# A change to a kernel

A Trainium2 kernel in raw Bass. Each change is traced through the code before it is run; then its result is given, and at the end why.

## The inputs

From the reference program:

~~~python
D_MODEL = 1024
BATCH = 1
SEQ = 256
DEPTH = 2
DEC_BATCH = 8
DEC_SEQ = 1
PAST_LEN = 2048
PAGE_SIZE = 128
N_EVEN = (DEPTH + 1) // 2
N_ODD = DEPTH // 2
GLA_HEADS = 4
GLA_DV = D_MODEL // 2 // GLA_HEADS
GLA_DK = GLA_DV // 2
GLA_KW = GLA_HEADS * GLA_DK
GLA_VW = GLA_HEADS * GLA_DV
GLA_GATE_RANK = 16
GLA_TAU = 16.0
GLA_CHUNK = 16
CONV_CH = D_MODEL // 2
CONV_WIDTH = 31
IN0_SIZES = (GLA_KW, GLA_KW, GLA_VW, GLA_VW, GLA_GATE_RANK, 2 * CONV_CH)
IN0_WIDTH = sum(IN0_SIZES)
MIX0_WIDTH = GLA_VW + CONV_CH
POOL_WINDOWS = (2, 4, 8, 16)
POOL_GROUPS = len(POOL_WINDOWS)
POOL_GC = D_MODEL // POOL_GROUPS
POOL_BUF = max(POOL_WINDOWS) - 1
MOE_GROUPS = 4
MOE_EXPERTS = 4
MOE_TOPK = 2
MOE_FF = 512
ALPHA = (2 * DEPTH) ** 0.25
BETA = (8 * DEPTH) ** -0.25
LN_EPS = 1e-5
kernel_name = "hybrid_gla_conformer_pool_hmoe_step"
~~~

The reference program's inputs, by name, type and shape:

~~~text
x_prompt: float32 [1, 256, 1024]
x_sample: float32 [8, 1, 1024]
state_gla: float32 [1, 8, 4, 64, 128]
state_conv: float32 [1, 8, 30, 512]
state_pool: float32 [1, 8, 15, 1024]
c_prompt: float32 [1, 1024]
c_sample: float32 [8, 1024]
w_ada: float32 [2, 2, 1024, 3072]
b_ada: float32 [2, 2, 3072]
ln_g: float32 [2, 2, 1024]
ln_b: float32 [2, 2, 1024]
w_in_even: float32 [1, 1024, 2576]
w_a2: float32 [1, 16, 256]
b_a: float32 [1, 256]
gla_norm_g: float32 [1, 512]
conv_w: float32 [1, 31, 512]
conv_b: float32 [1, 512]
conv_ln_g: float32 [1, 512]
conv_ln_b: float32 [1, 512]
w_out_even: float32 [1, 1024, 1024]
w_grp_pool: float32 [1, 4, 256, 256]
pool_scale: float32 [1, 1024]
w_out_odd: float32 [1, 1024, 1024]
w_coarse: float32 [2, 1024, 4]
b_coarse: float32 [2, 4]
w_fine: float32 [2, 4, 1024, 4]
b_fine: float32 [2, 4, 4]
w_gate: float32 [2, 4, 4, 1024, 512]
w_up: float32 [2, 4, 4, 1024, 512]
w_down: float32 [2, 4, 4, 512, 1024]
~~~

## The kernel

This version passes the check below. Parts that the changes do not touch are left out, as marked.

~~~python
from contextlib import ExitStack
import numpy as np
import concourse.bass as bass
from concourse import mybir
F32 = mybir.dt.float32
I32 = mybir.dt.int32
BF16 = mybir.dt.bfloat16
ALU = mybir.AluOpType
ACT = mybir.ActivationFunctionType
AX_X = mybir.AxisListType.X
P = 128
D = 1024
KD = D // P
SEQ = 256
NS = 8
T = SEQ + NS
TT = 3
HEADS, DK, DV = 4, 64, 128
TAPS = 31
HIST = TAPS - 1
CC = 4
PBUF = 15
WINDOWS = (2, 4, 8, 16)
EXPERTS = 16
FF = 512
KF = FF // P
C = 32
MAXCH = EXPERTS + (2 * T) // C + 1
STEPS = (T + C - 1) // C
ALPHA = (2 * 2) ** 0.25
EPS = 1e-5
TAU = 16.0
LEVELS = 7
RAMP = 16
NONE = 8192.0
FAR = 1e30
ADA_UNITS, ADA_FRONT = 6, 4
PIECES = [(0, 0, 4), (0, 4, 6), (1, 0, 4), (1, 4, 6), (2, 0, 3), (2, 3, 4), (2, 4, 6), (3, 0, 4), (3, 4, 6)]
V_LNG, V_LNB, V_BA, V_GN, V_CB, V_CLG, V_CLB, V_PS, V_CW = 96, 128, 160, 162, 166, 170, 174, 178, 186
V_ALL = V_CW + TAPS * CC
K_ID, K_ONE, K_TRI = 0, 128, 256
K_MASK = 384
K_TOKENS = K_MASK + LEVELS * 128
K_SLOT = K_TOKENS + SEQ + 4 * NS
K_BASE = K_SLOT + C
K_NCH = K_BASE + MAXCH + 2
K_TOK = K_NCH + STEPS
K_RCNT = K_TOK + TT
K_SELB = K_RCNT + 4 * RAMP
K_SELP = K_SELB + NS * DK
K_SELC = K_SELP + 4 * NS
K_VALID = K_SELC + 2 * NS
K_DESC = K_VALID + TT
K_HEAD = K_DESC + 4
K_NONE = K_HEAD + 7
K_ALL = K_NONE + TT
NSLOT = 9
RING = 6
LATE0 = 3200
SETS = [[(4, 5, 0), (6, 7, 8), (1, 2, 3)], [(6, 7, 8), (0, 1, 2), (3, 4, 5)]]
# ... lines 61 to 73 left out
PLAN = load_plan()
SLOT = dict(PLAN)
SET_FILLS = [[1, 1], [2 + EXPERTS // 3, 1 + EXPERTS // 3]]
FILL = {n: [s for m, s in PLAN[:i + 1] if len(m) == 2].count(SLOT[n]) for i, (n, _) in enumerate(PLAN)}
ORDER = [n for n, _ in PLAN]
def last_held(name):
    return [n for n in ORDER[:ORDER.index(name)] if SLOT[n] == SLOT[name]][-1:]
# ... lines 81 to 117 left out
    def __init__(self, eng, sem):
        self.eng, self.sem, self.value, self.done = eng, sem, {}, []
    def __call__(self, ins, signal=None):
        s = self.sem if signal is None else signal
        ins.then_inc(s, 1)
        self.value[s.name] = self.value.get(s.name, 0) + 1
        self.done.append((s, self.value[s.name]))
        return ins
    def sync(self, back=0):
        if len(self.done) > back:
            self.eng.wait_ge(*self.done[-1 - back])
def build(nc, I, O):
    with ExitStack() as ctx:
        def sb(name, shape, dt=F32):
            return ctx.enter_context(nc.sbuf_tensor(name, shape, dt))
        def sem(name):
            return ctx.enter_context(nc.semaphore(name))
# ... lines 135 to 139 left out
        htm = sb("htm", [P, TT, D])
# ... lines 141 to 155 left out
        used = [0]
        def part(cols, restart=None):
            if restart is not None:
                used[0] = restart
            a = used[0]
            used[0] += cols
            assert used[0] <= 9152, used[0]
            return work[:, a:a + cols]
# ... lines 164 to 174 left out
        qt = af[:, 0:4 * SEQ].rearrange("p (a t) -> p a t", a=2)
        kt = htm[:, 2, :].rearrange("p (a t) -> p a t", a=2)
        att = t2f[:, 0:HEADS * 3 * P].rearrange("p (h b t) -> p h b t", h=HEADS, b=3)
        kltm = t2f[:, HEADS * (SEQ + P):HEADS * (SEQ + 2 * P)].rearrange("p (a n) -> p a n", a=4)
        vtm = af[:, 0:2 * FF].rearrange("p (a n) -> p a n", a=2)
        vstm = af[:, 2 * FF:3 * FF]
        cs = af[:, 0:2 * D].rearrange("p (a n) -> p a n", a=2)
        conv_prod = part(2 * FF).rearrange("p (a n) -> p a n", a=2)
        wrep = part(FF)
        alr = stat[:, :]
        asmp = part(2 * NS).rearrange("p (a t) -> p a t", a=2)
# ... lines 186 to 188 left out
        TAPPED = len(tapped)
        SHARED = [(c, j) for c in (1, 3) for j in range(TAPS)] + [(2, j) for j in range(TAPS - 4, TAPS)]
        NSHARED = len(SHARED)
# ... lines 192 to 195 left out
        walr = t2f[:, 1536 + SEQ:1536 + SEQ + KD * 16].rearrange("p (k n) -> p k n", k=KD)
        state = htm[:, 0:2, :].rearrange("p a (b n) -> p (a b) n", n=2 * DV)
        PW = 16 + SEQ
        pa = part(KD * PW, 0).rearrange("p (k t) -> p k t", k=KD)
        pb = part(KD * PW).rearrange("p (k t) -> p k t", k=KD)
        wgrp = part(4 * 2 * SEQ).rearrange("p (g c n) -> p g c n", g=4, c=2)
        pbuf = part(D)
        psmp = part(KD * NS).rearrange("p (k b) -> p k b", k=KD)
        prow = htm[:, 2, :]
        silu = part(P, 0)
        hid = part(P)
        hidt = part(P)
        ysb = part(2 * P)
        sct = part(SEQ + 4 * NS)
        smp = part(P)
        gath = part(2 * P)
        hgc = part(2 * P)
        both = part(2 * TT * C).rearrange("p (i t c) -> p i t c", i=2, t=TT)
        pk = part(TT * C).rearrange("p (t c) -> p t c", t=TT)
        NCH = MAXCH + 1
        hot_r = t1f[:, 0:2 * TT * C].rearrange("p (i t c) -> p i t c", i=2, t=TT)
        hot_b = t1f[:, 256:256 + 2 * TT * NCH].rearrange("p (i t c) -> p i t c", i=2, t=TT)
        hot_c = t1f[:, 512:512 + 4 * TT * NCH].rearrange("p (i t b c) -> p i t b c", i=2, t=TT, b=2)
        past = t1f[:, 1024:1024 + 2 * TT * (NCH + 1)].rearrange("p (i t c) -> p i t c", i=2, t=TT)
        over = t1f[:, 1280:1280 + EXPERTS * STEPS].rearrange("p (e j) -> p e j", j=STEPS)
# ... lines 221 to 239 left out
        assert used[0] <= LATE0
        outb = htm
        tab = [sb(f"chunk_table{l}", [P, EXPERTS + 1], I32) for l in range(2)]
        bounds = [sb(f"expert_bounds{l}", [P, 6], I32) for l in range(2)]
        onef = sb("onef", [P, EXPERTS])
        epsb = sb("epsb", [P, 1])
        rowsA = t2f[:, 0:3 * P].rearrange("p (a n) -> p a n", a=3)
        ident = con[:, K_ID:K_ID + P]
        ones = con[:, K_ONE:K_ONE + P]
        tri = con[:, K_TRI:K_TRI + P]
        tokens = con[:, K_TOKENS:K_TOKENS + SEQ + 4 * NS]
        banks = ctx.enter_context(nc.psum_tensor("bank", [P, 8, 512], F32))
        bank = [banks[:, i, :] for i in range(8)]
        ASIDE = (12, 13, 14, 22, 23)
        def ada_bank(i):
            if i in ASIDE:
                return bank[7][:, 2 * P:]
            return bank[7 if i < 2 * ADA_UNITS else 3]
        def ada_rows_bank(i):
            return bank[6 if i <= 2 * ADA_UNITS or i == 22 else 2]
        fold = cT[:, 9 * KD:9 * KD + 18].rearrange("p (h w) -> p h w", h=2)
        GFIN, ROUTE = bank[0][:, 0:2 * DV], bank[6][:, 256:512]
        RANKS = bank[0][:, 0:64]
        POOLED = bank[6][:, 0:KD * NS]
        LN_SUM, LN_VAR = [bank[i][:, 0:T] for i in (4, 0, 0, 0)], [bank[i][:, 0:T] for i in (5, 1, 1, 1)]
        GU, HT, TABS = bank[0][:, 0:2 * P], bank[0][:, 2 * P:3 * P], bank[0][:, 3 * P:4 * P]
        GATH, Y, TURN = bank[1][:, 0:2 * P], bank[1][:, 2 * P:4 * P], bank[7][:, 0:2 * P]
        SUM = [bank[2 + i // 2][:, SEQ * (i % 2):SEQ * (i % 2 + 1)] for i in range(KD)]
        SAMPLES, SAMPLES_T = bank[6][:, 0:DK], bank[6][:, P:2 * P]
        MEAN_PART, VAR_PART = ([bank[i][:, 0:T] for i in n] for n in ((5, 0, 1, 0), (0, 4, 4, 4)))
        LOGITS, LOGITS_S = [bank[i][0:20, 0:SEQ] for i in (0, 4)], [bank[i][0:20, 0:NS] for i in (1, 5)]
        ACT_TILES = 6
        GROUPS = (3, 0, 1, 2)
        GROUP_TILES = [2 * g + c for g in GROUPS for c in range(2)]
        s_con, s_rows, s_x, s_c, s_small, s_state, s_hist = map(sem, (
            "constants_in", "vectors_in", "x_in", "c_in", "small_in", "state_in", "history_in"))
# ... lines 276 to 280 left out
        FINAL_AFFINE = {n: I[n].rearrange("l s d -> (l s) d")[3:4, :] for n in ("ln_g", "ln_b")}
        XT = [banks[:, 0:2, :], banks[:, 2:4, :], banks[0:NS, 6:8, :]]
# ... lines 283 to 292 left out
        def E(name):
            if name not in ev:
                ev[name] = sem(name)
            return ev[name]
        def unit_free(eng, name):
            for n in last_held(name):
                if n[0] == "ada":
                    eng.wait_ge(E("ada_units"), n[1] + 1)
                elif n[0] == "in":
                    eng.wait_ge(E("z_done"), Z_TILES.index((n[1], 3)) + 1)
                else:
                    eng.wait_ge(E(n[0] + "_done"), 4 * (n[1] + 1))
        def unit_ready(pe, name):
            pe.wait_ge(unit_in[SLOT[name]], 16 * FILL[name])
        def held(s):
            return ring[:, s, :] if s < RING else late[:, s - RING, :]
        def slot(name, m):
            return held(SLOT[name]).rearrange("p (k n) -> p k n", k=m)
        def bcast(ap, shape):
            return ap.broadcast_to(shape)
        w_in = I["w_in_even"][0]
        zcols = {"q": 0, "k": 256, "v": 512, "g": 1024, "alr": 1536, "ua": 1552, "ug": 2064}
        def ksplit(ap):
            return ap.rearrange("(k p) n -> p k n", p=P)
        def ada_slice(i):
            s, n = divmod(i, ADA_UNITS)
            return ksplit(I["w_ada"][s // 2, s % 2][:, FF * n:FF * (n + 1)])
        def unit_source(name):
            kind, n = name
            if kind == "ada":
                return ada_slice(n)
            if kind == "in":
                a = zcols["q" if n == "qk" else n]
                return ksplit(w_in[:, a:a + FF])
            return ksplit(I["w_out_even" if kind == "out0" else "w_out_odd"][0][:, FF * n:FF * (n + 1)])
        ONCE = {n: sem(n) for n in ("table_ready", "bounds_ready", "hots_ready", "tabs_done", "tabs_copied", "zeroed",
                                 "samples_copied", "samples_turned")}
        M = [{**ONCE, **{n: sem(f"{n}{l}") for n in (
            "pick_half", "picked", "gathered", "gath_copied", "turned", "chunk_ready", "gu_done", "silu_done",
            "hid_done", "ht_done", "ht_copied", "down_done", "y_copied", "scat_ready", "scattered")}} for l in range(2)]
        LN_BASE = [0, KD, 2 * KD + 1, 3 * KD + 1]
        VEC_ROWS = []
        for col, t, r0, name in ((0, 0, 0, "b_ada"), (V_LNG, 1, 0, "ln_g"), (V_LNB, 1, 32, "ln_b"),
                                 (V_BA, 1, 64, "b_a"), (V_GN, 1, 66, "gla_norm_g"), (V_CB, 1, 70, "conv_b"),
                                 (V_CLG, 1, 74, "conv_ln_g"), (V_CLB, 1, 78, "conv_ln_b"),
                                 (V_PS, 1, 82, "pool_scale"), (V_CW, 2, 0, "conv_w")):
            a = I[name]
            lead = " ".join("abc"[:len(a.shape) - 1])
            VEC_ROWS.append((col, r0, t, a.rearrange(f"{lead} (n p) -> ({lead} n) p", p=P)))
        N_ROWS, N_SMALL, N_ROUTE, N_HIST = len(VEC_ROWS), 2, 14, 2
        def ln_gain(idx, k):
            return vec[:, V_LNG + KD * idx + k:V_LNG + KD * idx + k + 1]
        def ln_bias(idx, k):
            return vec[:, V_LNB + KD * idx + k:V_LNB + KD * idx + k + 1]
        Z_UNITS = ("qk", "ug", "ua", "v", "g")
        Z_TILES = ([("alr", 0), ("qk", 0), ("la", 0), ("la", 1)] + [("qk", n) for n in range(1, 4)]
                   + [(nm, n) for n in range(4) for nm in ("ug", "ua")] + [(nm, n) for nm in ("v", "g") for n in range(4)])
        Z_BANK = [0, 1, 2, 3, 4, 5, 0] + [4 + i % 2 for i in range(16)]
        Z_BY = ["d" if nm in ("la", "ua") else "a" for nm, _ in Z_TILES]
        Z_COUNT = {w: Z_BY.count(w) for w in "ad"}
        def h_ready(eng, idx, k):
            if k < ACT_TILES:
                eng.wait_ge(E("ln_h"), ACT_TILES * idx + k + 1)
            else:
                eng.wait_ge(E("ln_h_last"), (KD - ACT_TILES) * idx + k - ACT_TILES + 1)
        def z_free(eng, i):
            eng.wait_ge(E("z_copied_" + Z_BY[i]), Z_BY[:i + 1].count(Z_BY[i]))
        def tap(j, c):
            return vec[:, V_CW + j * CC + c:V_CW + j * CC + c + 1]
        ATTENTION = ("v_tr0", "v_tr1", "vs_tr", "hist_done", "o_done", "kl_tr", "conv_rows_tr", "gfin_done", "os_done")
        def attended(name):
            return E("attention_step"), ATTENTION.index(name) + 1
        block = ctx.enter_context(nc.Block())
        @block.sync
        def _(sp):
# ... lines 368 to 370 left out
            def fill(name):
                sp.dma_start(slot(name, KD), unit_source(name)).then_inc(unit_in[SLOT[name]], 16)
            def expert_unit(l, i, e1):
                name = ("w_gate", "w_up", "w_down")[i]
                w = I[name][l].rearrange("g e d f -> (g e) d f")[e1]
                if not isinstance(e1, int):
                    w = w.rearrange("a d f -> (a d) f")
                return w.rearrange("(k p) n -> p k n" if i == 2 else "(p k) n -> p k n", p=P)
            def fill_expert(l, e, i, e1=None):
                name = (l, e, i)
                sp.dma_start(slot(name, KD if i < 2 else KF), expert_unit(l, i, e if e1 is None else e1))\
                    .then_inc((gu_in if i < 2 else down_in)[e % 3], 16)
            def fill_rest(l):
                sp.wait_ge(M[l]["table_ready"], l + 1)
                with sp.Fori(1, EXPERTS // 3) as ep:
                    for j in range(3):
                        e = sp.snap(3 * ep + j)
                        chunks = sp.value_load(tab[l][0:1, bass.ds(e - 2, 1)], min_val=1, max_val=MAXCH)
                        for i in range(3):
                            sp.wait_ge(M[l]["gu_done" if i < 2 else "down_done"], chunks)
                            fill_expert(l, j, i, bass.ds(e, 1))
                chunks = sp.value_load(tab[l][0:1, EXPERTS - 3:EXPERTS - 2], min_val=1, max_val=MAXCH)
                for i in range(3):
                    sp.wait_ge(M[l]["gu_done" if i < 2 else "down_done"], chunks)
                    fill_expert(l, EXPERTS - 1, i)
            for name in ORDER[:ORDER.index(("ada", 12)) + 1]:
# ... lines 397 to 421 left out
            for i in range(3):
                sp.wait_ge(M[0]["gu_done" if i < 2 else "down_done"], chunks14)
                fill(("ada", 15 + i))
            chunks15 = sp.value_load(tab[0][0:1, EXPERTS:EXPERTS + 1], min_val=1, max_val=MAXCH)
            sp.wait_ge(M[0]["gu_done"], chunks15)
            for i in range(2):
                fill(("out1", i))
            sp.wait_ge(M[0]["down_done"], chunks15)
            fill(("ada", 18))
            for i in range(19, 22):
# ... lines 432 to 453 left out
            chunks13 = sp.value_load(tab[1][0:1, EXPERTS - 2:EXPERTS - 1], min_val=1, max_val=MAXCH)
            sp.wait_ge(M[1]["gu_done"], chunks13)
            for i, n in enumerate(("ln_g", "ln_b")):
                sp.dma_start(final_rows[:, i, :], FINAL_AFFINE[n].broadcast_to([P, D])).then_inc(s_final, 16)
# ... lines 458 to 465 left out
        def _(pe):
# ... lines 467 to 497 left out
            def column_sums(name, src, dst):
                n = len(src)
                for i in range(n):
                    last = mm(dst, ones, src[i], start=(i == 0), stop=(i == n - 1))
                last.then_inc(E(name), 1)
            def partial_sums(dst, src, tiles, first):
                for q, m in enumerate(tiles):
                    last = mm(dst[C * q:C * (q + 1), :], ones[:, 0:C], src[:, m, :], start=first is not False, stop=not first,
                              tile_position=(0, C * q))
                return last
            def spread_sum(n, dst, name):
                pe.wait_ge(E("ln_part_copied"), n)
                mm(dst, ones, ln_part[:, :], start=True, stop=True).then_inc(E(name), 1)
            def layer_norm_sum(idx, half):
                pe.wait_ge(E("ln_r"), LN_BASE[idx] + 4 * half + 4)
                last = partial_sums(MEAN_PART[idx], t1, range(4 * half, 4 * half + 4), not half)
                if half:
                    last.then_inc(E("ln_part_done"), 1)
            def layer_norm_sum_x(idx):
                for half in range(2):
                    pe.wait_ge(E("ln_r"), LN_BASE[idx] + 4 * half + 5)
                    last = partial_sums(MEAN_PART[idx], x, range(4 * half, 4 * half + 4), not half)
                last.then_inc(E("ln_part_done"), 1)
            def layer_norm_mean(idx):
                spread_sum(2 * idx + 1, LN_SUM[idx], "ln_sum")
            def layer_norm_var(idx):
                for half in range(2):
                    pe.wait_ge(E("ln_sq"), 4 * idx + 2 * half + 2)
                    last = partial_sums(VAR_PART[idx], t2, range(4 * half, 4 * half + 4), not half)
                last.then_inc(E("ln_part_done"), 1)
            def layer_norm_spread(idx):
                spread_sum(2 * idx + 2, LN_VAR[idx], "ln_var")
            def token_major(use, src):
                for t in range(TT):
                    n = min(P, T - t * P)
                    for hf in range(2):
                        b = bank[2 * t + hf]
                        for m in range(4):
                            last = tr(b[0:n, P * m:P * (m + 1)], src[:, 4 * hf + m, t * P:t * P + n], ident)
                        last.then_inc(E("tm_tr"), 1)
            def token_major_out():
                def turn_x(t, k):
                    n = min(P, T - t * P)
                    return tr(XT[t][:, k // 4, P * (k % 4):P * (k % 4 + 1)], x[:, k, t * P:t * P + n], ident)
                for hf in range(2):
                    for k in range(4 * hf, 4 * hf + 4):
# ... lines 544 to 554 left out
            def routing(l):
# ... lines 556 to 565 left out
                for t in range(TT):
                    last = tr(ROUTE[:, 20 * t:20 * t + 20], lgt[:, P * t:P * (t + 1)], ident[0:20, 0:20])
                last.then_inc(E("route_logits"), 1)
            def ranks(l):
                pe.wait_ge(E("route_mask"), l + 1)
                pe.wait_ge(E("tm_a"), 2 * TT * l + 1)
                flat = mask4.rearrange("p t n -> p (t n)")
                mm(RANKS, tri, flat, start=True, stop=False)
                for t in range(1, TT + 1):
                    last = mm(RANKS[:, EXPERTS * t:], ones, flat[:, 0:EXPERTS * (TT + 1 - t)], start=False, stop=(t == TT))
                last.then_inc(E("route_ranks"), 1)
            def moe(l):
                m = M[l]
                def gather(n):
                    pe.wait_ge(m["picked"], n)
                    for t in range(TT):
                        for q in range(4):
                            last = mm(GATH[C * q:C * (q + 1), :], pk[:, t, :], htm[:, t, 2 * P * q:2 * P * (q + 1)],
                                      start=(t == 0), stop=(t == TT - 1), tile_position=(0, C * q))
                    last.then_inc(m["gathered"], 1)
                def turn(n):
                    pe.wait_ge(m["gath_copied"], n)
                    for b in range(2):
                        last = tr(TURN[:, P * b:P * (b + 1)], gath[:, P * b:P * (b + 1)], ident)
                    last.then_inc(m["turned"], 1)
                def tables():
                    pe.wait_ge(m["hots_ready"], l + 1)
                    for n in range(2 * TT):
                        i, t = divmod(n, TT)
                        for q in range(4):
                            last = mm(TABS[C * q:C * (q + 1), 0:2 * NCH], hot_r[:, i, t, :],
                                      hot_c[:, i, t].rearrange("p b c -> p (b c)"), start=(n == 0),
                                      stop=(n == 2 * TT - 1), tile_position=(0, C * q))
                    last.then_inc(m["tabs_done"], 1)
                def gate_up(wgu, ks):
                    for k in ks:
                        for q in range(4):
                            c0 = FF * k + P * q
                            last = mm(GU[C * q:C * (q + 1), :].rearrange("p (a n) -> p a n", a=2),
                                      hgc[:, P * (k % 2) + C * (k // 2):P * (k % 2) + C * (k // 2 + 1)],
                                      wgu[:, :, c0:c0 + P], start=(k == 0), stop=(k == KD - 1),
                                      tile_position=(0, C * q))
                    return last
                def down(wd):
                    for q in range(4):
                        for dq in range(4):
                            last = mm(Y[C * dq:C * (dq + 1), :], hidt[:, C * q:C * (q + 1)],
                                      wd[:, q, 2 * P * dq:2 * P * (dq + 1)], start=(q == 0), stop=(q == 3),
                                      tile_position=(0, C * dq))
                    last.then_inc(m["down_done"], 1)
                def clear_sums(*which):
                    nothing, finite = ysb.bitcast(BF16), con[:, 0:2 * P].bitcast(BF16)
                    for b in which:
                        n = 2 * NS * 4 if b == 6 else 2 * SEQ
                        mm(bank[b][:, 0:n], nothing[:, 0:P], finite[:, 0:n], start=True, stop=False)
                def rows_ready(n):
                    pe.wait_ge(m["scat_ready"], n)
                    pe.wait_ge(m["y_copied"], n)
                def sample_sums(final=False):
                    for q in range(4):
                        last = mm(SAMPLES[C * q:C * (q + 1), :], sct[:, SEQ:], ysb[:, DK * q:DK * (q + 1)], start=False, stop=final,
                                  tile_position=(0, C * q))
                    return last
                def scatter(final=False):
                    for b in range(2):
                        for dq in range(4):
                            r = slice(C * dq, C * (dq + 1))
                            last = mm(SUM[2 * dq + b], ysb[r, P * b:P * (b + 1)], sct[r, 0:SEQ], start=False, stop=final and b == 1,
                                      tile_position=(C * dq, 0))
                    return last
                pe.wait_ge(E("tm_a"), 2 * TT * (l + 1))
                pe.wait_ge(m["zeroed"], l + 1)
                clear_sums(2, 4, 5)
                gather(1)
                tables()
                pe.wait_ge(E("ada_copied"), (5, 9)[l])
                turn(1)
                clear_sums(6, 3)
                pe.wait_ge(m["tabs_copied"], l + 1)
                for n in ("y_copied", "scat_ready"):
                    pe.sem_inc(m[n], 1)
                pe.wait_ge(m["table_ready"], l + 1)
                pe.wait_ge(m["bounds_ready"], l + 1)
                def expert(j, lo, hi, both_filled, filled):
                    s = SETS[l][j]
                    wgu, wd = (ring, late)[s[0] >= RING][:, s[0] % RING:s[0] % RING + 2], slot((l, j, 2), KF)
                    with pe.Fori(lo, hi) as g:
                        g1, g2 = pe.snap(g + 1), pe.snap(g + 2)
                        pe.wait_ge(m["chunk_ready"], g1)
                        pe.wait_ge(gu_in[j], both_filled)
                        gate_up(wgu, range(KD)).then_inc(m["gu_done"], 1)
                        rows_ready(g1)
                        gather(g2)
                        scatter()
                        pe.wait_ge(m["hid_done"], g1)
                        tr(HT, hid, ident).then_inc(m["ht_done"], 1)
                        turn(g2)
                        sample_sums().then_inc(m["scattered"], 1)
                        pe.wait_ge(m["ht_copied"], g1)
                        pe.wait_ge(down_in[j], filled)
                        down(wd)
                def bounds_of(group, n):
                    word = pe.value_load(bounds[l][0:1, group], min_val=0, max_val=2 ** 24 - 1)
                    return [pe.snap(((word >> (6 * i)) & 63).with_bounds(min_val=0, max_val=MAXCH)) for i in range(n + 1)]
                with pe.Fori(0, EXPERTS // 3) as ep:
                    both_filled, filled = ([pe.snap(n * (ep + SET_FILLS[l][j])) for j in range(2)] for n in (32, 16))
                    b = bounds_of(bass.ds(ep, 1), 3)
                    for j in range(3):
# ... lines 674 to 676 left out
                total = pe.value_load(tab[l][0:1, EXPERTS:EXPERTS + 1], min_val=EXPERTS, max_val=MAXCH)
                g1 = pe.snap(total + 1)
                rows_ready(g1)
                sample_sums(True)
                scatter(True).then_inc(m["scattered"], 1)
                pe.wait_ge(m["chunk_ready"], g1)
                pe.wait_ge(m["samples_copied"], l + 1)
                tr(SAMPLES_T, smp, ident).then_inc(m["samples_turned"], 1)
            pe.wait_ge(s_con, 16)
            pe.wait_ge(E("silu_c"), 1)
            for k in range(KD):
                last = tr(bank[5][:, 9 * k:9 * k + 9], cs[0:9, 0, P * k:P * (k + 1)], ident[0:9, 0:9])
            last.then_inc(E("opening_tr"), 1)
            ada_unit(0)
            pe.wait_ge(s_rows, 16 * N_ROWS)
            for i, n in enumerate((96, 90, 124)):
                o = (0, 96, 186)[i]
                last = tr(bank[4][:, o:o + n], rowsA[0:n, i, :], ident[0:n, 0:n])
            last.then_inc(E("opening_tr"), 1)
            pe.wait_ge(s_x, 32)
            for k in range(KD):
                if k >= 4:
                    pe.wait_ge(E("x_copied"), k - 3)
                for t in range(TT):
                    n = min(P, T - t * P)
                    last = tr(bank[k % 4][:, t * P:t * P + n], htm[0:n, t, P * k:P * (k + 1)], ident[0:n, 0:n])
                last.then_inc(E("opening_tr"), 1)
            for i in range(1, ADA_FRONT):
# ... lines 705 to 768 left out
            def spread_v(i):
                if i >= 2:
                    pe.wait_ge(E("vb_taken"), i - 1)
                for bb in range(2):
                    b = 2 * i + bb
                    for r in range(2):
                        last = mm(bank[2 + i % 2][DK * r:DK * (r + 1), SEQ * bb:SEQ * (bb + 1)].rearrange(
                                      "p (a n) -> p a n", a=2),
                                  con[0:NS, K_SELB + DK * b:K_SELB + DK * (b + 1)], vs4[:, r], start=True, stop=True)
                last.then_inc(E("vb_done"), 1)
# ... lines 779 to 930 left out
        def _(act):
            fn = nc.scalar.activation
            A = Steps(act, act_n)
            def copy(dst, src, signal=None, scale=1.0):
                return A(fn(dst, src, ACT.Copy, scale=scale), signal)
            def ada_unit(i):
                act.wait_ge(E("ada_units"), i + 1)
                if i >= 2:
                    act.wait_ge(E("ada_tr"), i - 1)
                copy(ada_rows[:, i % 2, :], ada_rows_bank(i)[:, 0:2 * P], E("ada_rows_copied"))
            act.dma_start(htm[:, 0:2, :], I["x_prompt"][0].rearrange("(t p) d -> p t d", p=P)).then_inc(s_x, 16)
            act.wait_ge(s_c, 32)
            A(fn(cs[0:9, 1, :], cs[0:9, 0, :], ACT.Sigmoid), E("c_sig"))
            act.wait_ge(E("htm_zeroed"), 1)
            act.dma_start(htm[0:NS, 2, :], I["x_sample"][:, 0, :]).then_inc(s_x, 16)
            for _, r, c, src in VEC_ROWS:
                act.dma_start(rowsA[r:r + src.shape[0], c, :], src).then_inc(s_rows, 16)
# ... lines 948 to 971 left out
            def level_exp(s):
                act.wait_ge(E("level_diff"), s)
                A(fn(dE[:, 2 * SEQ * (s % 2):2 * SEQ * (s % 2 + 1)], dE[:, 2 * SEQ * (s % 2):2 * SEQ * (s % 2 + 1)],
                     ACT.Exp), E("level_exp"))
# ... lines 976 to 1036 left out
            def warm_up(func):
                i = next(warmed)
                A(fn(warm[:, i:i + 1], epsb[:, :], func))
# ... lines 1040 to 1061 left out
            def layer_norm(idx, units=()):
                s = idx + 1
                act.wait_ge(E("ln_part_done"), 2 * idx + 1)
                copy(ln_part[:, :], MEAN_PART[idx], E("ln_part_copied"))
                for p in range(4):
                    act.wait_ge(E("ln_c"), 4 * idx + p + 1)
# ... lines 1068 to 1070 left out
                act.wait_ge(E("ln_part_done"), 2 * idx + 2)
                copy(ln_part[:, :], VAR_PART[idx], E("ln_part_copied"))
                act.wait_ge(E("ln_var"), idx + 1)
                A(fn(stat[:, :], LN_VAR[idx], ACT.Sqrt, scale=1.0 / (C * D), bias=epsb[:, 0:1]), E("ln_std"))
# ... lines 1075 to 1089 left out
            def token_major(use, dst, t):
                n = min(P, T - t * P)
                for hf in range(2):
                    act.wait_ge(E("tm_tr"), 6 * use + 2 * t + hf + 1)
                    copy(dst[0:n, t, :].rearrange("p (k m i) -> p m k i", k=KD, m=KD)[:, 4 * hf:4 * (hf + 1)],
                         bank[2 * t + hf][0:n, :].rearrange("p (m i k) -> p m k i", m=4, k=KD), E("tm_a"))
            def routing_logits(l):
                act.wait_ge(E("logits_zeroed"), l + 1)
                act.wait_ge(E("route_logits"), 3 * l + 2)
                A(fn(lgt[:, 0:SEQ], LOGITS[l], ACT.Identity, bias=br[:, l:l + 1]), E("route_lg"))
            def routing_exp(l, i):
                act.wait_ge(E("route_d"), 2 * l + i)
                A(fn(small[5 * i - 4], small[5 * i - 5], ACT.Exp), E("route_e"))
            def moe(l):
                m = M[l]
                act.wait_ge(m["gathered"], 1)
                copy(gath, GATH, m["gath_copied"])
                act.wait_ge(m["turned"], 1)
                copy(hgc, TURN, m["chunk_ready"])
                act.wait_ge(m["table_ready"], l + 1)
                total = act.value_load(tab[l][0:1, EXPERTS:EXPERTS + 1], min_val=EXPERTS, max_val=MAXCH)
                with act.Fori(0, total) as g:
                    g1, g2 = act.snap(g + 1), act.snap(g + 2)
                    act.wait_ge(m["gu_done"], g1)
                    fn(silu, GU[:, 0:P], ACT.Silu).then_inc(m["silu_done"], 1)
                    act.wait_ge(m["gathered"], g2)
                    fn(gath, GATH, ACT.Copy).then_inc(m["gath_copied"], 1)
                    act.wait_ge(m["ht_done"], g1)
                    fn(hidt, HT, ACT.Copy).then_inc(m["ht_copied"], 1)
                    act.wait_ge(m["turned"], g2)
                    fn(hgc, TURN, ACT.Copy).then_inc(m["chunk_ready"], 1)
                    act.wait_ge(m["down_done"], g1)
                    act.wait_ge(m["scattered"], g1)
                    fn(ysb, Y, ACT.Copy).then_inc(m["y_copied"], 1)
            def route(l, units):
                routing_logits(l)
                token_major(l, htm, 0)
                routing_exp(l, 1)
                token_major(l, htm, 1)
                routing_exp(l, 2)
                if l:
                    act.wait_ge(E("mix0_stored"), 2)
                token_major(l, htm, 2)
                for i in units:
                    ada_unit(i)
# ... lines 1135 to 1142 left out
            for i in range(2):
                copy(prow[0:PBUF + NS, 512 * i:512 * (i + 1)], bank[i][0:PBUF + NS, :], E("prow_copied"))
            for i, m in enumerate(GROUP_TILES):
                act.wait_ge(E("grp_done"), i + 1)
# ... lines 1147 to 1161 left out
        def _(dve):
            v = nc.vector
            S = Steps(dve, dve_n)
            def tt(out, a, b, op, signal=None):
                return S(v.tensor_tensor(out, a, b, op), signal)
            def ts(out, a, s1, s2, op0, op1, signal=None):
                return S(v.tensor_scalar(out, a, s1, s2, op0, op1), signal)
            def stt(out, a, s, b, op0, op1, signal=None):
                return S(v.scalar_tensor_tensor(out=out, in0=a, scalar=s, in1=b, op0=op0, op1=op1), signal)
            def one_op(out, a, s1, op, signal=None):
                return S(v.tensor_scalar(out, a, s1, None, op), signal)
# ... lines 1173 to 1204 left out
            def fold_norm(s):
                g, b = (ln_scaled[:, i, KD * (s - 1):KD * s].unsqueeze(2).broadcast_to([P, KD, 9]) for i in range(2))
                shift, scale, spare = (ada[:, s, KD * i:KD * (i + 1), :] for i in range(3))
                S.sync()
                tt(spare, scale, b, ALU.mult)
                tt(scale, scale, g, ALU.mult)
                S.sync()
                tt(shift, shift, spare, ALU.add, E("modulation"))
            def modulate0():
                S.sync()
                tt(h[:, :, SEQ:T], x[:, :, SEQ:T], ada[:, 0, KD:2 * KD, 1:9], ALU.mult)
                S.sync()
                tt(h[:, :, SEQ:T], h[:, :, SEQ:T], ada[:, 0, 0:KD, 1:9], ALU.add)
                for k in range(KD):
                    ts(h[:, k, 0:SEQ], x[:, k, 0:SEQ], ada[:, 0, KD + k, 0:1], ada[:, 0, k, 0:1], ALU.mult, ALU.add,
                       E("h0_ready"))
            def projected(name, s, b0):
                S.sync()
                for m in range(KD):
                    dve.wait_ge(E(name + "_done"), m + 1)
                    src = bank[b0 + m % 4][:, 0:T]
                    tt(stat[:, NS * m:NS * (m + 1)], src[:, SEQ:T], ada[:, s, 2 * KD + m, 1:9], ALU.mult)
                    stt(t1[:, m, 0:SEQ], src[:, 0:SEQ], ada[:, s, 2 * KD + m, 0:1], x[:, m, 0:SEQ], ALU.mult, ALU.add,
                        E(name + "_taken"))
                    S.sync(1)
                    tt(t1[:, m, SEQ:T], stat[:, NS * m:NS * (m + 1)], x[:, m, SEQ:T], ALU.add, E("ln_r"))
            def clear_chunk(l):
                S(v.memset(lgt[:, T:], 0.0), E("logits_zeroed"))
                S(v.memset(mask4[:, TT, :], 0.0))
                S(v.memset(ysb, 0.0))
                S(v.memset(sct, 0.0), M[l]["zeroed"])
# ... lines 1236 to 1240 left out
                def modulation():
                    ada_copy(idx + 1, 3 if idx == 1 else 0)
                    fold_norm(idx + 1)
# ... lines 1244 to 1286 left out
            def gated(n):
                i = Z_TILES.index(("ua", n))
                dve.wait_ge(E("z_done"), i + 1)
                dve.wait_ge(E("z_copied_a"), Z_BY[:i].count("a"))
                tt(glu[:, n, HIST:HIST + T], bank[Z_BANK[i]][:, 0:T], sg[:, n, :], ALU.mult, E("z_copied_d"))
            def level_diff(s):
                b2 = 2 ** (s - 1)
                S.sync()
                view = lambda ap: ap.rearrange("p (m s j) -> p m s j", s=2, j=b2)
                bb, dd = view(bcum), view(dE[:, 2 * SEQ * (s % 2):2 * SEQ * (s % 2 + 1)])
                m = SEQ // b2
                ref = bb[:, :, 0, b2 - 1:b2].broadcast_to([P, m, b2])
                tt(dd[:, :, 1, :], bb[:, :, 1, :], ref, ALU.subtract)
                tt(dd[:, :, 0, :], ref, bb[:, :, 0, :], ALU.subtract, E("level_diff"))
            def level_qk(s):
                dve.wait_ge(E("level_exp"), s)
                if s >= 3:
                    dve.wait_ge(E("level_done"), s - 1)
                ex = dE[:, 2 * SEQ * (s % 2):2 * SEQ * (s % 2 + 1)].rearrange("p (a t) -> p a t", a=2)
                c = slice(SEQ * (s % 2), SEQ * (s % 2 + 1))
                tt(qt[:, :, c], q_[:, :, 0:SEQ], ex, ALU.mult)
                tt(kt[:, :, c], k_[:, :, 0:SEQ], ex, ALU.mult, E("level_qk"))
# ... lines 1309 to 1330 left out
            def taps(i0, i1):
                for c, j in tap_order[i0:i1]:
                    if j == 0:
                        ts(t1[:, 4 + c, 0:SEQ], glu[:, c, 0:SEQ], tap(0, c), vec[:, V_CB + c:V_CB + c + 1],
                           ALU.mult, ALU.add)
                    else:
                        dve.wait_ge(*newest[c])
                        stt(t1[:, 4 + c, 0:SEQ], glu[:, c, j:j + SEQ], tap(j, c), t1[:, 4 + c, 0:SEQ], ALU.mult, ALU.add,
                            None)
                    newest[c] = S.done[-1]
# ... lines 1341 to 1361 left out
            def state_update(i):
                dve.wait_ge(E("vb_done"), i + 1)
                b = bank[2 + i % 2]
                for a in range(2):
                    pv = b.rearrange("p (b a n) -> p b a n", b=2, a=2)[:, :, a, :]
                    tt(pv, pv, k_[:, a, SEQ + 2 * i:SEQ + 2 * i + 2].unsqueeze(2).broadcast_to([P, 2, DV]), ALU.mult)
                S.sync()
                tt(state[:, 2 * i:2 * i + 2, :], state[:, 2 * i:2 * i + 2, :],
                   b.rearrange("p (b n) -> p b n", b=2), ALU.add, E("state_new") if i == 3 else E("vb_taken"))
# ... lines 1371 to 1451 left out
            def first_of(out, eq, top):
                S.sync()
                tt(eq, eq, con[:, K_DESC:K_DESC + 4].unsqueeze(1).broadcast_to([P, TT, 4]), ALU.mult)
                S.sync()
                S(v.tensor_reduce(top, eq, AX_X, ALU.max))
                S.sync()
                tt(out, eq, top.broadcast_to([P, TT, 4]), ALU.is_equal)
# ... lines 1459 to 1567 left out
                stt(packed[:, 1], tabf[:, 2:18:3], 4096.0, packed[:, 0], ALU.mult, ALU.add)
                S.sync()
                stt(packed[:, 0], tabf[:, 3:19:3], 262144.0, packed[:, 1], ALU.mult, ALU.add)
                S.sync()
                S(v.tensor_copy(bounds[l][:, :], packed[:, 0]), M[l]["bounds_ready"])
            def moe(l):
                m = M[l]
                s = 2 * l + 1
                gate = ada[:, s, 2 * KD:, :]
                dve.wait_ge(m["tabs_done"], l + 1)
                S(v.tensor_copy(tabs, TABS[:, 0:2 * NCH]), m["tabs_copied"])
                dve.wait_ge(m["tabs_copied"], l + 1)
                total = dve.value_load(tab[l][0:1, EXPERTS:EXPERTS + 1], min_val=EXPERTS, max_val=MAXCH)
                with dve.Fori(0, total) as g:
                    g1 = dve.snap(g + 1)
                    dve.wait_ge(m["silu_done"], g1)
                    v.scalar_tensor_tensor(out=hid, in0=silu, scalar=tabs[:, bass.ds(NCH + g, 1)], in1=GU[:, P:2 * P],
                                           op0=ALU.mult, op1=ALU.mult).then_inc(m["hid_done"], 1)
                    dve.wait_ge(m["scattered"], g1)
                    v.tensor_scalar(sct, tokens, tabs[:, bass.ds(g, 1)], None, ALU.is_equal)\
                        .then_inc(m["scat_ready"], 1)
                dve.wait_ge(m["scattered"], dve.snap(total + 1))
                raw = stat[:, 0:NS * KD].rearrange("p (k b) -> p k b", k=KD)
                S(v.tensor_copy(smp.rearrange("p (i n) -> p i n", i=2), SAMPLES.unsqueeze(1).broadcast_to([P, 2, DK])),
                  m["samples_copied"])
                for i in range(KD):
                    if i == 4:
                        dve.wait_ge(m["samples_turned"], l + 1)
                        for hf in range(2):
                            r = slice(DK * hf, DK * (hf + 1))
                            view = lambda ap: ap.rearrange("p (q r) b -> p r q b", r=2)
                            tt(view(raw[r]), SAMPLES_T[r].rearrange("p (r h q b) -> p h r q b", r=2, h=2, q=4)[:, hf],
                               view(gate[r, :, 1:9]), ALU.mult)
                        S.sync()
                        tt(x[:, :, SEQ:T], x[:, :, SEQ:T], raw, ALU.add, E("ln_r"))
                    stt(x[:, i, 0:SEQ], SUM[i], gate[:, i, 0:1], x[:, i, 0:SEQ], ALU.mult, ALU.add, E("ln_r"))
# ... lines 1604 to 1637 left out
        def _(pool):
            v = nc.gpsimd
            B = Steps(pool, pool_n)
            def store(dst, src):
                stores[0] += 1
                pool.dma_start(dst, src).then_inc(s_out, 16)
# ... lines 1644 to 1697 left out
            def moe(l):
                m = M[l]
                all_r = hot_r.rearrange("p i t c -> p (i t) c")
                all_b = hot_b.rearrange("p i t c -> p (i t) c")
                flat = both.rearrange("p i t c -> p (i t) c")
                def picks(g, g1):
                    v.tensor_tensor(flat, all_r, all_b[:, :, bass.ds(g, 1)].broadcast_to([P, 2 * TT, C]), ALU.mult)\
                        .then_inc(m["pick_half"], 1)
                    pool.wait_ge(m["pick_half"], g1)
                    v.tensor_tensor(pk, both[:, 0], both[:, 1], ALU.add).then_inc(m["picked"], 1)
                pool.wait_ge(E("picks_ready"), l + 1)
                picks(0, 1)
                pool.wait_ge(m["table_ready"], l + 1)
                total = pool.value_load(tab[l][0:1, EXPERTS:EXPERTS + 1], min_val=EXPERTS, max_val=MAXCH)
                with pool.Fori(1, pool.snap(total + 1)) as g:
                    pool.wait_ge(m["gathered"], pool.snap(g))
                    picks(g, pool.snap(g + 1))
            moe(0)
# ... lines 1716 to 1726 left out
_INS = ["x_prompt", "x_sample", "state_gla", "state_conv", "state_pool", "c_prompt", "c_sample", "w_ada", "b_ada",
# ... lines 1728 to 1730 left out
_OUTS = [(1, SEQ, D), (NS, 1, D), (1, 1, HEADS, DK, DV), (1, 1, HIST, FF), (1, 1, PBUF, D),
         (1, NS, HEADS, DK, DV), (1, NS, HIST, FF), (1, NS, PBUF, D)]
def kernel(**inputs):
# ... lines 1734 to 1740 left out
    for name, a in arrays.items():
        ins[name[3:]] = nc.dram_tensor(name, a.shape, mybir.dt.from_np(a.dtype), kind="ExternalInput").ap()
    outs = [nc.dram_tensor(f"out_{i}", s, F32, kind="ExternalOutput").ap() for i, s in enumerate(_OUTS)]
# ... lines 1744 to 1747 left out
~~~

## The check

Each version is built for the chip and then run in the instruction-level simulator with its race detector on. The run must end, and the outputs must be finite and agree with the reference within bounds. A version can fail by a data race, a semaphore race, a deadlock, NaN or inf, wrong values, a read of memory that it has not written, or a refusal by the build. The simulator fills memory that was never written with NaN and refuses most reads of bytes that still belong to an earlier tile.

## Change 1, to the kernel above

~~~diff
--- before.py
+++ after.py
@@ -208,7 +208,6 @@
         ysb = part(2 * P)
         sct = part(SEQ + 4 * NS)
         smp = part(P)
-        gath = part(2 * P)
         hgc = part(2 * P)
         both = part(2 * TT * C).rearrange("p (i t c) -> p i t c", i=2, t=TT)
         pk = part(TT * C).rearrange("p (t c) -> p t c", t=TT)
@@ -262,8 +261,8 @@
         RANKS = bank[0][:, 0:64]
         POOLED = bank[6][:, 0:KD * NS]
         LN_SUM, LN_VAR = [bank[i][:, 0:T] for i in (4, 0, 0, 0)], [bank[i][:, 0:T] for i in (5, 1, 1, 1)]
-        GU, HT, TABS = bank[0][:, 0:2 * P], bank[0][:, 2 * P:3 * P], bank[0][:, 3 * P:4 * P]
-        GATH, Y, TURN = bank[1][:, 0:2 * P], bank[1][:, 2 * P:4 * P], bank[7][:, 0:2 * P]
+        GU, TABS = bank[0][:, 0:2 * P], bank[0][:, 3 * P:4 * P]
+        GATH, Y = bank[1][:, 0:2 * P], bank[7][:, 0:2 * P]
         SUM = [bank[2 + i // 2][:, SEQ * (i % 2):SEQ * (i % 2 + 1)] for i in range(KD)]
         SAMPLES, SAMPLES_T = bank[6][:, 0:DK], bank[6][:, P:2 * P]
         MEAN_PART, VAR_PART = ([bank[i][:, 0:T] for i in n] for n in ((5, 0, 1, 0), (0, 4, 4, 4)))
@@ -328,8 +327,7 @@
         ONCE = {n: sem(n) for n in ("table_ready", "bounds_ready", "hots_ready", "tabs_done", "tabs_copied", "zeroed",
                                  "samples_copied", "samples_turned")}
         M = [{**ONCE, **{n: sem(f"{n}{l}") for n in (
-            "pick_half", "picked", "gathered", "gath_copied", "turned", "chunk_ready", "gu_done", "silu_done",
-            "hid_done", "ht_done", "ht_copied", "down_done", "y_copied", "scat_ready", "scattered")}} for l in range(2)]
+            "pick_half", "picked", "gathered", "chunk_ready", "gu_done", "silu_done", "hid_done", "hid_turned", "down_done", "y_copied", "scat_ready", "scattered")}} for l in range(2)]
         LN_BASE = [0, KD, 2 * KD + 1, 3 * KD + 1]
         VEC_ROWS = []
         for col, t, r0, name in ((0, 0, 0, "b_ada"), (V_LNG, 1, 0, "ln_g"), (V_LNB, 1, 32, "ln_b"),
@@ -580,14 +578,10 @@
                     pe.wait_ge(m["picked"], n)
                     for t in range(TT):
                         for q in range(4):
-                            last = mm(GATH[C * q:C * (q + 1), :], pk[:, t, :], htm[:, t, 2 * P * q:2 * P * (q + 1)],
+                            last = mm(GATH[C * q:C * (q + 1), :].rearrange("p (k i) -> p k i", k=KD), pk[:, t, :],
+                                      htm[:, t, :].rearrange("p (k q i) -> p q k i", k=KD, q=4)[:, q],
                                       start=(t == 0), stop=(t == TT - 1), tile_position=(0, C * q))
                     last.then_inc(m["gathered"], 1)
-                def turn(n):
-                    pe.wait_ge(m["gath_copied"], n)
-                    for b in range(2):
-                        last = tr(TURN[:, P * b:P * (b + 1)], gath[:, P * b:P * (b + 1)], ident)
-                    last.then_inc(m["turned"], 1)
                 def tables():
                     pe.wait_ge(m["hots_ready"], l + 1)
                     for n in range(2 * TT):
@@ -600,10 +594,9 @@
                 def gate_up(wgu, ks):
                     for k in ks:
                         for q in range(4):
-                            c0 = FF * k + P * q
-                            last = mm(GU[C * q:C * (q + 1), :].rearrange("p (a n) -> p a n", a=2),
-                                      hgc[:, P * (k % 2) + C * (k // 2):P * (k % 2) + C * (k // 2 + 1)],
-                                      wgu[:, :, c0:c0 + P], start=(k == 0), stop=(k == KD - 1),
+                            cols = wgu[:, :, FF * k:FF * (k + 1)].rearrange("p a (j q i) -> p q a j i", j=KF, q=4)[:, q]
+                            last = mm(GU[C * q:C * (q + 1), :].rearrange("p (a j i) -> p a j i", a=2, j=KF),
+                                      hgc[:, C * k:C * (k + 1)], cols, start=(k == 0), stop=(k == KD - 1),
                                       tile_position=(0, C * q))
                     return last
                 def down(wd):
@@ -639,7 +632,6 @@
                 gather(1)
                 tables()
                 pe.wait_ge(E("ada_copied"), (5, 9)[l])
-                turn(1)
                 clear_sums(6, 3)
                 pe.wait_ge(m["tabs_copied"], l + 1)
                 for n in ("y_copied", "scat_ready"):
@@ -657,11 +649,8 @@
                         rows_ready(g1)
                         gather(g2)
                         scatter()
-                        pe.wait_ge(m["hid_done"], g1)
-                        tr(HT, hid, ident).then_inc(m["ht_done"], 1)
-                        turn(g2)
                         sample_sums().then_inc(m["scattered"], 1)
-                        pe.wait_ge(m["ht_copied"], g1)
+                        pe.wait_ge(m["hid_turned"], g1)
                         pe.wait_ge(down_in[j], filled)
                         down(wd)
                 def bounds_of(group, n):
@@ -1102,22 +1091,12 @@
                 A(fn(small[5 * i - 4], small[5 * i - 5], ACT.Exp), E("route_e"))
             def moe(l):
                 m = M[l]
-                act.wait_ge(m["gathered"], 1)
-                copy(gath, GATH, m["gath_copied"])
-                act.wait_ge(m["turned"], 1)
-                copy(hgc, TURN, m["chunk_ready"])
                 act.wait_ge(m["table_ready"], l + 1)
                 total = act.value_load(tab[l][0:1, EXPERTS:EXPERTS + 1], min_val=EXPERTS, max_val=MAXCH)
                 with act.Fori(0, total) as g:
-                    g1, g2 = act.snap(g + 1), act.snap(g + 2)
+                    g1 = act.snap(g + 1)
                     act.wait_ge(m["gu_done"], g1)
                     fn(silu, GU[:, 0:P], ACT.Silu).then_inc(m["silu_done"], 1)
-                    act.wait_ge(m["gathered"], g2)
-                    fn(gath, GATH, ACT.Copy).then_inc(m["gath_copied"], 1)
-                    act.wait_ge(m["ht_done"], g1)
-                    fn(hidt, HT, ACT.Copy).then_inc(m["ht_copied"], 1)
-                    act.wait_ge(m["turned"], g2)
-                    fn(hgc, TURN, ACT.Copy).then_inc(m["chunk_ready"], 1)
                     act.wait_ge(m["down_done"], g1)
                     act.wait_ge(m["scattered"], g1)
                     fn(ysb, Y, ACT.Copy).then_inc(m["y_copied"], 1)
@@ -1574,15 +1553,21 @@
                 m = M[l]
                 s = 2 * l + 1
                 gate = ada[:, s, 2 * KD:, :]
+                dve.wait_ge(m["gathered"], 1)
+                S(v.transpose(hgc, GATH), m["chunk_ready"])
                 dve.wait_ge(m["tabs_done"], l + 1)
                 S(v.tensor_copy(tabs, TABS[:, 0:2 * NCH]), m["tabs_copied"])
                 dve.wait_ge(m["tabs_copied"], l + 1)
                 total = dve.value_load(tab[l][0:1, EXPERTS:EXPERTS + 1], min_val=EXPERTS, max_val=MAXCH)
                 with dve.Fori(0, total) as g:
-                    g1 = dve.snap(g + 1)
+                    g1, g2 = dve.snap(g + 1), dve.snap(g + 2)
                     dve.wait_ge(m["silu_done"], g1)
                     v.scalar_tensor_tensor(out=hid, in0=silu, scalar=tabs[:, bass.ds(NCH + g, 1)], in1=GU[:, P:2 * P],
                                            op0=ALU.mult, op1=ALU.mult).then_inc(m["hid_done"], 1)
+                    dve.wait_ge(m["hid_done"], g1)
+                    v.transpose(hidt, hid).then_inc(m["hid_turned"], 1)
+                    dve.wait_ge(m["gathered"], g2)
+                    v.transpose(hgc, GATH).then_inc(m["chunk_ready"], 1)
                     dve.wait_ge(m["scattered"], g1)
                     v.tensor_scalar(sct, tokens, tabs[:, bass.ds(g, 1)], None, ALU.is_equal)\
                         .then_inc(m["scat_ready"], 1)
~~~

### Trace

1. The hunks, in order.
 - `gath` (256 columns of `work`) goes, so `hgc`, `both`, `pk` and later parts move down by 256.
 - `HT` and `TURN` go; `Y` moves from `bank[1][:, 256:512]` to `bank[7][:, 0:256]`; `GATH` stays in bank 1 and `GU`, `TABS` in bank 0.
 - Semaphores `gath_copied`, `turned`, `ht_done`, `ht_copied` go; `hid_turned` is new.
 - `gather` selects interleaved `htm` columns; `turn` goes.
 - `gate_up` reads `hgc` as `C * k` and picks interleaved weight columns.
 - The PE prologue loses `turn(1)`; the PE loop loses `tr(HT, ...)`, `turn(g2)` and waits on `hid_turned`.
 - ACT loses three copies per trip and two before the loop.
 - DVE gains one transpose before the loop and two per trip.

2. Index map of the gather. `token_major` on ACT stores feature 128m+8i+k at column 128k+16m+i, so `htm` column 128k+r holds feature 8r+k. The new gather puts column 128k+32q+i into `GATH[32q+c, 32k+i]` for chunk row c. The Trainium skill on VectorE states that its transpose turns independent 32x32 blocks. Hence `hgc[32q+i, 32k+c]` holds column 128k+(32q+i), that is feature 8p+k with p=32q+i. The expert gate and up weights load by `"(p k) n -> p k n"`, so partition p of block k is row 8p+k. `hgc[:, C * k:C * (k + 1)]` matches it for k=0, 3 and 7.

3. Index map of the hidden layer. The weight slice is `[128, 2, 512]`; `(j q i)` with 4, 4, 32 gives `[128, 2, 4, 32]` after `[:, q]`. So `GU[32q+c, 128a+32j+i]` is hidden unit 128j+32q+i. Half a=0 is gate and a=1 is up, as `GU[:, 0:P]` and `GU[:, P:2 * P]` expect. `hid` keeps the layout, and its block transpose gives `hidt[32q+i, 32j+c]` = unit 128j+p. `down` pairs `hidt[:, C*q:C*(q+1)]` with `wd[:, q, ...]`, whose rows are 128q+p. These agree. The scale from `tabs` is per partition: row 32q+c belongs to chunk row c in every quadrant, as before, because `TABS` is replicated over the four q.

4. Shapes and coverage. Each gate-up matmul has 2*4*32=256 outputs, each gather 8*32=256; both fit one 512-column bank. All four quadrants and all 256 columns of `GATH` are written before a transpose. `GATH`/`hgc` are 128x256 and `hid`/`hidt` 128x128, multiples of 32. VectorE may read PSUM with one input, and both outputs are in SBUF. The skill does not restrict this 32x32 transpose to 2-byte data. All quadrants map to themselves, so no partition crosses a quadrant.

5. Prologue. PE: `gather(1)` gives `gathered`=1, then `tables()` gives `tabs_done`. DVE waits `gathered` 1, transposes, gives `chunk_ready`=1, waits `tabs_done`, copies `tabs`. PE waits `ada_copied`, clears banks 6 and 3, then waits `tabs_copied`. Could DVE's new first wait starve PE? `gather(1)` needs `picked` 1, which Pool gives after `picks_ready`, and `tm_a` and `zeroed`; nothing printed makes any of them depend on DVE's `moe` body. `chunk_ready` now has DVE as its only incrementing engine.

6. Trip g=0. PE passes `chunk_ready` 1, runs `gate_up`, `gu_done`=1. It passes `rows_ready(1)` by its own two increments, runs `gather(2)`, a scatter of zero rows, and `scattered`=1, then waits `hid_turned` 1. ACT gives `silu_done`=1. DVE writes `hid`, waits `hid_done` 1, transposes, gives `hid_turned`=1, waits `gathered` 2, gives `chunk_ready`=2, waits `scattered` 1, gives `scat_ready`=2. PE runs `down(0)`; ACT gives `y_copied`=2. The cycle closes without a mutual wait.

7. Middle trip g=5. PE needs `chunk_ready` 6, given by DVE in trip 4 after `gathered` 6. It needs `scat_ready` 6 and `y_copied` 6, both from trip 4. Last trip g=total-1: `gather(total+1)` uses Pool's last pick, DVE gives `chunk_ready`=total+1, and PE's closing `chunk_ready` wait for total+1 is met.

8. Is `hgc` overwritten while `gate_up(g)` reads it? DVE had to pass `silu_done` g+1, which ACT gives after `gu_done` g+1. That wait orders it.

9. Is `hidt` overwritten while `down(g-1)` reads it, now that ACT's `down_done` wait no longer guards that write? DVE writes `hidt` in trip g after `silu_done` g+1, hence after `gate_up(g)` completed. `down(g-1)` stands before `gate_up(g)` on PE, and the skill on TensorE says matmuls start and complete in program order. The write is ordered.

10. `hid` within DVE: the read after write has `dve.wait_ge(m["hid_done"], g1)`. The next write of `hid` follows `silu_done` g+2; that rests on `gate_up(g+1)`, behind PE's `hid_turned` g+1 wait, so the transpose has finished.

11. Bank 0: `gate_up(g+1)` may overwrite `GU` only after `chunk_ready` g+2, which DVE signals after its completed `hid` operation and so after ACT's Silu. `TABS` is read before the loop starts, by `tabs_copied`. ACT and DVE reads of `GU` are separated by `silu_done`.

12. Bank 1: `gather(g2)` overwrites the block DVE transposed for `chunk_ready` g+1, and PE waited for exactly that value at the top of the trip. `Y` no longer shares the bank, so no ACT read meets the gather there.

13. Bank 7: `down(g)` is behind `rows_ready(g1)`, so ACT's copy of `Y` from trip g-1 is complete. The upper half belongs to `ASIDE` modulation units; the PE wait on `ada_copied`, kept before the loop, precedes the first `down`. Lines 674 to 676 and `ada_unit` on PE are left out, but the printed loop body puts no such group inside `down`. The q=0 matmul of each quadrant starts its own group, and q=1..3 follow directly.

14. The layout shift: `hgc` takes columns 1056 to 1311, `both` 1312 to 1503, `pk` 1504 to 1599. `silu` to `smp` stay put. `pa` spanned 0 to 2175, so in layer 1 old and new `hgc` lie in that same earlier buffer, whose use precedes that layer's projection and routing. The total shrinks. Later parts at lines 221 to 239 are left out and shift together.

15. Waits lost with ACT's copies: after its loop ACT holds `down_done` total, which follows the final gather on PE, so later ACT writes cannot meet reads of `htm` or `pk`. PE's final `chunk_ready` wait frees bank 1, and `rows_ready(total+1)` frees bank 7.

16. No fault stands. The riskiest new access is DVE's write of `hidt` against `down(g-1)`; `dve.wait_ge(m["silu_done"], g1)` closes it through `gu_done`. The remaining doubt is in the left-out lines and in the transpose operand rules. The forecast is that the version passes.

Verdict before the run: it passes the check (chance of passing: 86 in 100).

### Result

The version passed the check. It also gave the right result on a Trainium2 chip.

## Why change 1 passed

A near version failed with a data race:

~~~text
PsumBankConflict: PSUM bank conflict (core 0): PE WRITE(bank) and the earlier DVE READ(bank) both use PSUM bank 1, partitions 0-31, and nothing orders them: the earlier instruction is DVE instruction #301 and engine PE is only synchronized with DVE instructions through #300.
Prior Instruction I-3965 : DVE StreamTranspose wait:S[gathered0]>=R[DVE_tmp_3962] out=[dt.float32@big_set+1056:[[15616, 128], [1, 256]]] in=[dt.float32@bank_set+512:[[4096, 128], [1, 256]]]  update:S[chunk_ready0]++1
[cut]
~~~

From that version to this one:

~~~diff
--- before.py
+++ after.py
@@ -263,5 +263,5 @@
         LN_SUM, LN_VAR = [bank[i][:, 0:T] for i in (4, 0, 0, 0)], [bank[i][:, 0:T] for i in (5, 1, 1, 1)]
         GU, TABS = bank[0][:, 0:2 * P], bank[0][:, 3 * P:4 * P]
-        GATH, Y = bank[1][:, 0:2 * P], bank[1][:, 2 * P:4 * P]
+        GATH, Y = bank[1][:, 0:2 * P], bank[7][:, 0:2 * P]
         SUM = [bank[2 + i // 2][:, SEQ * (i % 2):SEQ * (i % 2 + 1)] for i in range(KD)]
         SAMPLES, SAMPLES_T = bank[6][:, 0:DK], bank[6][:, P:2 * P]
~~~

The weakest place is `down(wd)` in the same trip as the second DVE transpose. PE issues `down` after `pe.wait_ge(m["hid_turned"], g1)`. DVE signals `hid_turned` and then runs `v.transpose(hgc, GATH)`, which reads bank 1 and signals `chunk_ready`. PE does not wait for that `chunk_ready` value until the next trip, so nothing orders `down(g)` against this read.

The placement `GATH, Y = bank[1][:, 0:2 * P], bank[7][:, 0:2 * P]` keeps it right: `down` writes bank 7 while DVE reads bank 1.

The near version differs only there, with `Y` in `bank[1][:, 2 * P:4 * P]`. Its message names a PE write and the DVE StreamTranspose reading `bank_set+512`, updating `chunk_ready0`. PE was synchronized only through #300, which is likely the `hidt` transpose; the PE writer is likely `down`, since the message does not print it. The columns are disjoint, but the rule in the message and on the Trainium skill's PSUM page goes by bank and quadrant.

In the kernel before the change `Y` also lay in bank 1. There `turn(g2)` waited for `gath_copied` before `down`, and that wait left with `turn`. The near version on a chip: not run.

The trace in hindsight. Right outcome, but the main risk was not closed. Step 12 came nearest: it saw that `Y` left bank 1, yet gave only "no ACT read meets the gather there". That pair was already ordered by `y_copied` in `rows_ready(g1)`. The pair that matters, `down(g)` writing `Y` against DVE reading `GATH`, is in no step, and step 16 named `hidt` as the riskiest access.

Step 13 is false in "q=1..3 follow directly": `dq` is the inner loop, so three matmuls for the other quadrants stand between two of one quadrant.

The index maps, semaphore counts and offsets recount correctly; `hgc` at 1056 matches `big_set+1056`. The result supports the fp32 transpose operands and the layout doubts. Steps 13 and 14 leaned partly on left-out lines.

To carry over. When an evacuation copy and the wait behind it are replaced by another engine's direct PSUM read, list every later PE write to that whole bank, disjoint columns included, and find the wait or the separate bank that keeps it from the new read.
